# A change to a kernel

A Trainium2 kernel in Tile. Each change is traced through the code before it is run; then its result is given, and at the end why.

## The inputs

From the reference program:

~~~python
D_MODEL = 1024
BATCH = 1
SEQ = 2048
DEPTH = 1
N_MIXERS = 4
D_FF = 4 * D_MODEL
RMS_EPS = 1e-6
CONV_KERNEL = 31
SHORT_CONV = 3
FOX_HEADS = 16
FOX_HEAD_DIM = D_MODEL // FOX_HEADS
Q_BLOCK = 128
GLA_HEADS = 4
GLA_DK = D_MODEL // 2
GLA_DV = D_MODEL
GLA_DK_HEAD = GLA_DK // GLA_HEADS
GLA_DV_HEAD = GLA_DV // GLA_HEADS
GLA_GATE_RANK = 16
GLA_TAU = 16.0
GLA_CHUNK = 64
kernel_name = "interleaved_conv_fox_gla_hybrid"
_drawn_inputs = setup_inputs
def setup_inputs(seed: int = 0) -> dict:
    key = jax.random.key(seed)
    ks = iter(jax.random.split(key, 40))
    f32 = jnp.float32
    def nrm(shape, scale):
        return jax.random.normal(next(ks), shape, f32) * scale
    def gain(shape):
        return 1.0 + nrm(shape, 0.05)
    nA, nB, nC, nD = (_layers_of(m) for m in range(N_MIXERS))
    D = D_MODEL
    return {
        "x": nrm((BATCH, SEQ, D), 1.0),
        "mix_norm": gain((DEPTH, D)),
        "mlp_norm": gain((DEPTH, D)),
        "mlp_w1": nrm((DEPTH, D, D_FF), D ** -0.5),
        "mlp_w2": nrm((DEPTH, D_FF, D), D_FF ** -0.5),
        "a_w_in": nrm((nA, D, 2 * D), D ** -0.5),
        "a_b_in": nrm((nA, 2 * D), 0.02),
        "a_conv_w": nrm((nA, CONV_KERNEL, D), CONV_KERNEL ** -0.5),
        "a_conv_b": nrm((nA, D), 0.02),
        "a_ln_g": gain((nA, D)),
        "a_ln_b": nrm((nA, D), 0.02),
        "a_w_out": nrm((nA, D, D), D ** -0.5),
        "a_b_out": nrm((nA, D), 0.02),
        "b_w_in": nrm((nB, D, 3 * D), D ** -0.5),
        "b_conv_w": nrm((nB, SHORT_CONV, D), SHORT_CONV ** -0.5),
        "b_w_out": nrm((nB, D, D), D ** -0.5),
        "c_w_qkv": nrm((nC, D, 3 * D), D ** -0.5),
        "c_q_norm": gain((nC, FOX_HEAD_DIM)),
        "c_k_norm": gain((nC, FOX_HEAD_DIM)),
        "c_w_f": nrm((nC, D, FOX_HEADS), 0.1 * D ** -0.5),
        "c_b_f": 2.0 + nrm((nC, FOX_HEADS), 1.0),
        "c_w_out": nrm((nC, D, D), D ** -0.5),
        "d_w_in": nrm((nD, D, 2 * GLA_DK + 2 * GLA_DV), D ** -0.5),
        "d_w_g1": nrm((nD, D, GLA_GATE_RANK), D ** -0.5),
        "d_w_g2": nrm((nD, GLA_GATE_RANK, GLA_DK), GLA_GATE_RANK ** -0.5),
        "d_b_g": nrm((nD, GLA_DK), 0.02),
        "d_o_norm": gain((nD, GLA_DV_HEAD)),
        "d_w_out": nrm((nD, GLA_DV, D), GLA_DV ** -0.5),
    }
def setup_inputs(seed=0):
    import zlib
    import numpy as np
    out = dict(_drawn_inputs(seed))
    spreads = {}
    factors = {'a_b_in': 4.834, 'a_conv_b': 2.802, 'a_ln_b': 5.095, 'a_b_out': 3.09}
    for name, (base, spread) in spreads.items():
        noise = np.random.default_rng([zlib.crc32(name.encode()), seed]).standard_normal(out[name].shape)
        drawn = base * np.exp(spread * noise) if base else spread * noise
        out[name] = __import__('jax').numpy.asarray(drawn.astype(out[name].dtype))
    for name, factor in factors.items():
        out[name] = (out[name] * factor).astype(out[name].dtype)
    return out
~~~

## The kernel

This version passes the check below.

~~~python
from contextlib import ExitStack
import numpy as np
import concourse.bass as bass
import concourse.tile as tile
from concourse import mybir
from concourse._compat import with_exitstack
from concourse.masks import make_identity
F32 = mybir.dt.float32
F32R = mybir.dt.float32r
AF = mybir.ActivationFunctionType
ALU = mybir.AluOpType
PSUM = bass.MemoryType.PSUM
P = 128
D = 1024
S = 2048
F = 4096
TAPS = 31
HALO = TAPS - 1
EPS = 1e-6
T = 512
NB = S // T
KD = D // P
NF = F // P
G = 4
NG = NF // G
HK = 4
HW_ = HALO + T + 2
V_MIX, V_BIN, V_CB, V_LG, V_LB, V_BO, V_MLP = 0, 8, 24, 32, 40, 48, 56
NV = 64
@with_exitstack
def conformer_mlp(ctx: ExitStack, tc, xT, w_in, w_out, w1, w2, vecs, conv_w, outT):
    nc = tc.nc
    pool = lambda name, **k: ctx.enter_context(tc.tile_pool(name=name, **k))
    const = pool("const", bufs=1)
    sb = pool("sb", bufs=1)
    dram = pool("dram", bufs=1, space=bass.MemoryType.DRAM)
    psp = pool("psp", bufs=5, space=PSUM)
    psc = pool("psc", bufs=2, space=PSUM)
    psl = pool("psl", bufs=1, space=PSUM)
    vec = const.tile([P, NV], F32, name="vec")
    nc.sync.dma_start(vec, vecs)
    cw = const.tile([P, KD, TAPS], F32, name="cw")
    nc.sync.dma_start(cw, conv_w)
    ident = const.tile([P, P], F32, name="ident")
    make_identity(nc, ident)
    ones = const.tile([P, P], F32, name="ones")
    nc.vector.memset(ones, 1.0)
    inv = const.tile([P, P], F32, name="inv")
    nc.vector.memset(inv, 1.0 / D)
    mhalf = const.tile([P, NB], F32, name="mhalf")
    nc.gpsimd.memset(mhalf, -0.5)
    def v(col):
        return vec[:, col : col + 1]
    def split(src, tag, bufs, eng):
        hl = sb.tile([P, 2, T], F32R, name=tag, tag=tag, bufs=bufs)
        nc.scalar.copy(hl[:, 0, :], src)
        eng.tensor_sub(hl[:, 1, :], src, hl[:, 0, :].bitcast(F32))
        return hl
    def act_split(src, eng=nc.vector):
        return split(src, "act", 2 * KD, eng)
    def hid_split(src, eng=nc.vector):
        return split(src, "hid", 2 * G, eng)
    def load_w(src, eng=nc.vector, sp=None):
        raw = sb.tile([P, T], F32, name="raw", tag="raw", bufs=4)
        nc.sync.dma_start(raw, src)
        hl = sp(raw, eng) if sp else split(raw, "w", 6, eng)
        return hl.rearrange("p s (k m) -> p s k m", m=P)
    def mm(ps, ws, xs):
        n = len(ws) * HK
        for k in range(n):
            w = ws[k // HK]
            for i, (a, b) in enumerate(((0, 0), (0, 1), (1, 0))):
                nc.tensor.matmul(
                    ps,
                    lhsT=w[:, a, k % HK, :],
                    rhs=xs[k][:, b, :],
                    start=k == 0 and i == 0,
                    stop=k == n - 1 and i == 2,
                )
    def bank():
        return psp.tile([P, T], F32, name="ps", tag="ps")
    def wide():
        return sb.tile([P, HW_], F32, name="h", tag="h", bufs=2 * KD)
    def tmp(name, ln=False):
        return sb.tile([P, T], F32, name=name, tag="lt" if ln else "t", bufs=3 if ln else 4)
    def stream(name, src, n=T):
        t = sb.tile([P, HW_], F32, name=name, tag="st", bufs=5)
        nc.sync.dma_start(t[:, :n], src)
        return t[:, :n]
    def x_tile(k, b):
        return stream("xt", xT[k * P : (k + 1) * P, b * T : (b + 1) * T])
    class Stats:
        def __init__(self, ln, eng=nc.gpsimd):
            self.ln, self.eng, self.acc = ln, eng, None
        def bank(self):
            return psl.tile([P, T], F32, name="lps", tag="lps")
        def buf(self, name):
            return sb.tile([P, T], F32, name=name, tag="lstat" if self.ln else "stat", bufs=4 if self.ln else 4)
        def add(self, k, t, eng=None):
            eng = eng or self.eng
            if k == 0:
                self.acc = t
            elif k == 1:
                out = self.buf("acc")
                eng.tensor_add(out, self.acc, t)
                self.acc = out
            else:
                eng.tensor_add(self.acc, self.acc, t)
        def add_square(self, k, t, eng=None):
            q = tmp("sq", self.ln)
            nc.scalar.activation(q, t, AF.Square)
            self.add(k, q, eng)
        def mean(self):
            with tc.high_priority():
                pm = self.bank()
                nc.tensor.matmul(pm, lhsT=inv, rhs=self.acc, start=True, stop=True)
                out = self.buf("mean")
                nc.scalar.copy(out, pm)
            return out
        def rstd(self):
            with tc.high_priority():
                pv = self.bank()
                for t in range(T // P):
                    nc.tensor.matmul(
                        pv[:, t : t + 1],
                        lhsT=self.acc[:, t * P : (t + 1) * P],
                        rhs=inv[:, 0:1],
                        start=True,
                        stop=True,
                    )
                var = sb.tile([P, T // P], F32, name="var", tag="var", bufs=2)
                nc.vector.tensor_scalar_add(var, pv[:, : T // P], EPS)
                r = sb.tile([P, T // P], F32, name="r", tag="r", bufs=2)
                nc.gpsimd.tensor_tensor(r, var, mhalf, op=ALU.pow)
                dg = self.buf("dg")
                for t in range(T // P):
                    nc.vector.tensor_scalar_mul(dg[:, t * P : (t + 1) * P], ident, r[:, t : t + 1])
                pr = self.bank()
                nc.tensor.matmul(pr, lhsT=ones, rhs=dg, start=True, stop=True)
                out = self.buf("rstd")
                nc.scalar.copy(out, pr)
            return out
    def x_kept(k, b):
        t = wide()[:, :T]
        nc.sync.dma_start(t, xT[k * P : (k + 1) * P, b * T : (b + 1) * T])
        return t
    def scaled(k, x):
        hl = sb.tile([P, 2, T], F32R, name="act", tag="act", bufs=2 * KD)
        nc.scalar.mul(hl[:, 0, :], x, v(V_MIX + k))
        nc.vector.scalar_tensor_tensor(
            hl[:, 1, :], x, v(V_MIX + k), hl[:, 0, :].bitcast(F32), ALU.mult, ALU.subtract
        )
        return hl
    def normed(k, x, rs, sp):
        xn = tmp("xn")
        nc.vector.scalar_tensor_tensor(xn, x, v(V_MIX + k), rs, ALU.mult, ALU.mult)
        return sp(xn)
    tails = [const.tile([P, HALO], F32, name=f"tail{j}") for j in range(KD)]
    spill = [[dram.tile([P, HALO + T], F32, name=f"spill{j}_{i}") for i in range(2)] for j in range(KD)]
    conv_out = [[dram.tile([P, T], F32, name=f"conv{j}_{i}") for i in range(2)] for j in range(KD)]
    def glu_weights(j, eng=nc.gpsimd, sp=None):
        return [[load_w(w_in[c, h], eng, sp) for h in range(2)] for c in (j, KD + j)]
    def glu(j, b, w, xs, rs=None):
        pa, pg = bank(), bank()
        mm(pa, w[0], xs)
        mm(pg, w[1], xs)
        sg = tmp("sg")
        if rs is None:
            nc.scalar.activation(sg, pg, AF.Sigmoid, bias=v(V_BIN + KD + j))
        else:
            nc.vector.tensor_mul(sg, pg, rs)
            nc.scalar.activation(sg, sg, AF.Sigmoid, bias=v(V_BIN + KD + j))
            ar = tmp("ar")
            nc.vector.tensor_mul(ar, pa, rs)
            pa = ar
        keep = b < 2
        h = wide() if keep else sb.tile([P, HW_], F32, name="hs", tag="st", bufs=5)
        nc.vector.scalar_tensor_tensor(h[:, HALO : HALO + T], pa, v(V_BIN + j), sg, ALU.add, ALU.mult)
        if b == 0:
            nc.gpsimd.memset(h[:, :HALO], 0.0)
        else:
            nc.scalar.copy(h[:, :HALO], tails[j])
        if b < NB - 1:
            nc.scalar.copy(tails[j], h[:, T : T + HALO])
        if not keep:
            nc.sync.dma_start(spill[j][b - 2], h[:, : HALO + T])
        return h
    def conv(j, h):
        acc = psc.tile([P, T], F32, name="cacc", tag="cacc")
        nc.vector.tensor_scalar(acc, h[:, 0:T], cw[:, j, 0:1], v(V_CB + j), ALU.mult, ALU.add)
        for k in range(1, TAPS):
            out = acc if k < TAPS - 1 else h[:, HALO : HALO + T]
            nc.vector.scalar_tensor_tensor(out, h[:, k : k + T], cw[:, j, k : k + 1], acc, ALU.mult, ALU.add)
        return h[:, HALO : HALO + T]
    def ln_tail(j, xc, rs):
        y = tmp("y", True)
        nc.vector.tensor_mul(y, xc, rs)
        s = tmp("s", True)
        nc.scalar.activation(s, y, AF.Silu, scale=v(V_LG + j), bias=v(V_LB + j))
        return act_split(s)
    def conv_kept(hs):
        st = Stats(True)
        for j in range(KD):
            st.add(j, conv(j, hs[j]))
        return st
    def ln_kept(hs, st):
        mu = st.mean()
        for j in range(KD):
            xc = hs[j][:, HALO : HALO + T]
            nc.vector.tensor_sub(xc, xc, mu)
            st.add_square(j, xc, nc.vector)
        rs = st.rstd()
        return [ln_tail(j, hs[j][:, HALO : HALO + T], rs) for j in range(KD)]
    def centred(j, i, mu):
        c = stream("c", conv_out[j][i])
        nc.vector.tensor_sub(c, c, mu)
        return c
    def conv_spilled(i):
        st = Stats(True)
        for j in range(KD):
            c = conv(j, stream("hc", spill[j][i], HALO + T))
            st.add(j, c)
            nc.sync.dma_start(conv_out[j][i], c)
        mu = st.mean()
        for j in range(KD):
            st.add_square(j, centred(j, i, mu), nc.vector)
        return mu, st.rstd()
    def ln_spilled(i, mu, rs):
        return [ln_tail(j, centred(j, i, mu), rs) for j in range(KD)]
    def project(b, ss, eng=nc.vector):
        x2 = []
        st = Stats(False)
        for m in range(KD):
            w = [load_w(w_out[m, h], eng) for h in range(2)]
            ps = bank()
            mm(ps, w, ss)
            o = sb.tile([P, HW_], F32, name="h", tag="h", bufs=2 * KD)[:, :T]
            nc.vector.scalar_tensor_tensor(o, ps, v(V_BO + m), x_tile(m, b), ALU.add, ALU.add)
            x2.append(o)
            st.add_square(m, o)
        rs = st.rstd()
        xs = []
        for m in range(KD):
            xn = tmp("xn2")
            nc.vector.scalar_tensor_tensor(xn, x2[m], v(V_MLP + m), rs, ALU.mult, ALU.mult)
            xs.append(act_split(xn))
        return x2, xs
    def mlp_up(g, xs, eng=nc.vector):
        hid = [[] for _ in xs]
        for j in range(G):
            w = [load_w(w1[g * G + j, h], eng) for h in range(2)]
            for i, x in enumerate(xs):
                ps = bank()
                mm(ps, w, x)
                r = tmp("relu")
                nc.scalar.activation(r, ps, AF.Relu)
                s = tmp("s2")
                nc.scalar.activation(s, r, AF.Square)
                hid[i].append(hid_split(s))
        return hid
    def mlp_down(g, blocks, hid, x2, eng=nc.vector):
        for m in range(KD):
            w = load_w(w2[g, m], eng)
            for i, b in enumerate(blocks):
                ps = bank()
                mm(ps, [w], hid[i])
                nc.vector.tensor_add(x2[i][m], x2[i][m], ps)
                if g == NG - 1:
                    nc.sync.dma_start(outT[m * P : (m + 1) * P, b * T : (b + 1) * T], x2[i][m])
    def mlp(g, blocks, x2, xs, eng=nc.vector):
        mlp_down(g, blocks, mlp_up(g, xs, eng), x2, eng)
    xs, hs = {b: [] for b in range(NB)}, {0: [], 1: []}
    x0, w = [], [[], []]
    for k in range(KD):
        x0.append(x_kept(k, 0))
        if k % HK == 0:
            for i in range(2):
                w[i].append(load_w(w_in[i * KD, k // HK]))
        xs[0].append(scaled(k, x0[k]))
    st = Stats(False, nc.vector)
    for k in range(KD):
        st.add_square(k, x0[k])
    rs0 = st.rstd()
    ws = [w] + [glu_weights(1, nc.gpsimd, hid_split)]
    x1 = [x_kept(k, 1) for k in range(KD)]
    hs[0].append(glu(0, 0, ws[0], xs[0], rs0))
    st = Stats(False, nc.vector)
    for k in range(KD):
        st.add_square(k, x1[k])
    rs1 = st.rstd()
    ws.append(glu_weights(2, nc.gpsimd, hid_split))
    for k in range(KD):
        xs[1].append(normed(k, x1[k], rs1, act_split))
    hs[0] += [glu(j, 0, ws[j], xs[0], rs0) for j in (1, 2)]
    hs[1] += [glu(j, 1, ws[j], xs[1]) for j in range(3)]
    def late_blocks():
        st = Stats(False)
        for k in range(KD):
            yield st.add_square(k, x_tile(k, 2))
        rs = st.rstd()
        for k in range(KD):
            yield xs[2].append(normed(k, x_tile(k, 2), rs, lambda t: hid_split(t, nc.gpsimd)))
        st = Stats(False)
        for k in range(KD):
            yield st.add_square(k, x_tile(k, 3))
        rs = st.rstd()
        for k in range(KD):
            yield xs[3].append(normed(k, x_tile(k, 3), rs, lambda t: act_split(t, nc.gpsimd)))
    late = late_blocks()
    def advance(n):
        for _ in range(n):
            next(late, None)
    for j in range(3, KD):
        w = glu_weights(j)
        hs[0].append(glu(j, 0, w, xs[0], rs0))
        advance(3)
        hs[1].append(glu(j, 1, w, xs[1]))
        advance(3 if j < KD - 1 else KD)
    def glu_late(j):
        w = glu_weights(j)
        for b in (2, 3):
            glu(j, b, w, xs[b])
    for j in range(KD - 1):
        glu_late(j)
    ss = ln_kept(hs[0], conv_kept(hs[0]))
    a2, a = project(0, ss, nc.gpsimd)
    glu_late(KD - 1)
    for g in range(2):
        mlp(g, [0], [a2], [a], nc.gpsimd)
    hid = mlp_up(2, [a], nc.gpsimd)
    ss = ln_kept(hs[1], conv_kept(hs[1]))
    b2, b = project(1, ss, nc.gpsimd)
    mlp_down(2, [0], hid, [a2], nc.gpsimd)
    for g in range(3):
        mlp(g, [1], [b2], [b])
    for g in range(3, NG):
        mlp(g, [0, 1], [a2, b2], [a, b])
    st = [conv_spilled(i) for i in range(2)]
    ss = [ln_spilled(i, *st[i]) for i in range(2)]
    a2, a = project(2, ss[0])
    b2, b = project(3, ss[1])
    mlp(0, [2], [a2], [a])
    mlp(0, [3], [b2], [b])
    for g in range(1, NG):
        mlp(g, [2, 3], [a2, b2], [a, b])
def _tiles(w, group=HK):
    k, m = w.shape
    t = w.reshape(k // (group * P), group, P, m // P, P).transpose(3, 0, 2, 1, 4)
    return np.ascontiguousarray(t.reshape(m // P, k // (group * P), P, group * P))
def _cols(a):
    return a.reshape(-1, P).T
def kernel(**inputs):
    import concourse.bacc as bacc
    from concourse.bass_utils import run_bass_kernel_spmd
    a = {k: np.asarray(v) for k, v in inputs.items()}
    arrays = {
        "xT": np.ascontiguousarray(a["x"][0].T),
        "w_in": _tiles(a["a_w_in"][0]),
        "w_out": _tiles(a["a_w_out"][0]),
        "w1": _tiles(a["mlp_w1"][0]),
        "w2": np.ascontiguousarray(_tiles(a["mlp_w2"][0]).transpose(1, 0, 2, 3)),
        "vecs": np.ascontiguousarray(
            np.concatenate(
                [
                    _cols(a[n][0])
                    for n in ("mix_norm", "a_b_in", "a_conv_b", "a_ln_g", "a_ln_b", "a_b_out", "mlp_norm")
                ],
                axis=1,
            )
        ),
        "conv_w": np.ascontiguousarray(a["a_conv_w"][0].reshape(TAPS, KD, P).transpose(2, 1, 0)),
    }
    nc = bacc.Bacc("TRN2", target_bir_lowering=False, num_devices=1)
    args = [
        nc.dram_tensor(f"in_{n}", x.shape, mybir.dt.from_np(x.dtype), kind="ExternalInput").ap()
        for n, x in arrays.items()
    ]
    args.append(nc.dram_tensor("outT", (D, S), F32, kind="ExternalOutput").ap())
    with tile.TileContext(nc) as tc:
        conformer_mlp(tc, *args)
    r = run_bass_kernel_spmd(nc, [{f"in_{n}": x for n, x in arrays.items()}], core_ids=[0])
    return np.ascontiguousarray(r.results[0]["outT"].T)[None]
~~~

## The check

Each version is built for the chip and then run in the instruction-level simulator with its race detector on. The run must end, and the outputs must be finite and agree with the reference within bounds. A version can fail by a data race, a semaphore race, a deadlock, NaN or inf, wrong values, a read of memory that it has not written, or a refusal by the build. The simulator fills memory that was never written with NaN and refuses most reads of bytes that still belong to an earlier tile. Tile gives a tile its slot at its first write; tiles of one tag take their slots in the order in which the code first writes them, while other ready work may be reordered; a deadlock over slots is found when the kernel is built. The race detector takes semaphore waits and drains, with what follows from them, as order. Queue order serves between TensorE's matmuls and transposes, except in the row-tile case below; on another engine it does not order a compute instruction's write after an earlier compute instruction's read, whatever the distance. It also counts as data races, when nothing orders them, two engines on one PSUM bank and 32-partition quadrant, reads included; two matmuls from different row tiles of one tiling mode into one bank and quadrant; and two Pool instructions in which different Q7 cores both read or both write the same 16 partitions, the cores being counted from each operand's start partition. A wait on an engine's compute instruction covers its earlier compute instructions. Most reads of SBUF or PSUM bytes last written under another tensor's name are refused, padding included.

## Change 1, to the kernel above

~~~diff
--- before.py
+++ after.py
@@ -23,8 +23,9 @@
 NF = F // P
 G = 4
 NG = NF // G
-HK = 4
-HW_ = HALO + T + 2
+START_W = ((0, 0, 2), (1, 1, 2), (2, 0, 2), (3, 1, 2), (4, 0, 2), (4, 1, 2), (6, 0, 2), (6, 1, 2))
+WAIT, GAP, LATE, START = 6, 8, 2, ((6, 8), (6, 8))
+HT = HALO + T
 V_MIX, V_BIN, V_CB, V_LG, V_LB, V_BO, V_MLP = 0, 8, 24, 32, 40, 48, 56
 NV = 64
 @with_exitstack
@@ -40,51 +41,76 @@
     vec = const.tile([P, NV], F32, name="vec")
     nc.sync.dma_start(vec, vecs)
     cw = const.tile([P, KD, TAPS], F32, name="cw")
-    nc.sync.dma_start(cw, conv_w)
     ident = const.tile([P, P], F32, name="ident")
     make_identity(nc, ident)
-    ones = const.tile([P, P], F32, name="ones")
-    nc.vector.memset(ones, 1.0)
+    nc.vector.tensor_scalar_mul(ident, ident, float(D))
     inv = const.tile([P, P], F32, name="inv")
     nc.vector.memset(inv, 1.0 / D)
     mhalf = const.tile([P, NB], F32, name="mhalf")
     nc.gpsimd.memset(mhalf, -0.5)
     def v(col):
         return vec[:, col : col + 1]
-    def split(src, tag, bufs, eng):
-        hl = sb.tile([P, 2, T], F32R, name=tag, tag=tag, bufs=bufs)
+    def halves(hl, src, eng):
         nc.scalar.copy(hl[:, 0, :], src)
         eng.tensor_sub(hl[:, 1, :], src, hl[:, 0, :].bitcast(F32))
+    def act_tile():
+        return sb.tile([P, 2, T], F32R, name="act", tag="act", bufs=2 * KD)
+    def hid_tile():
+        return sb.tile([P, 2, T], F32R, name="hid", tag="hid", bufs=2 * G)
+    def act_split(src, eng=nc.vector):
+        hl = act_tile()
+        halves(hl, src, eng)
         return hl
-    def act_split(src, eng=nc.vector):
-        return split(src, "act", 2 * KD, eng)
     def hid_split(src, eng=nc.vector):
-        return split(src, "hid", 2 * G, eng)
-    def load_w(src, eng=nc.vector, sp=None):
-        raw = sb.tile([P, T], F32, name="raw", tag="raw", bufs=4)
+        hl = hid_tile()
+        halves(hl, src, eng)
+        return hl
+    def raw_w():
+        return sb.tile([P, KD * P], F32, name="raw", tag="raw", bufs=2)
+    def w_tile():
+        return sb.tile([P, 2, KD * P], F32R, name="w", tag="w", bufs=3)
+    def load_w(src, eng=nc.vector):
+        raw, hl = raw_w(), w_tile()
         nc.sync.dma_start(raw, src)
-        hl = sp(raw, eng) if sp else split(raw, "w", 6, eng)
-        return hl.rearrange("p s (k m) -> p s k m", m=P)
-    def mm(ps, ws, xs):
-        n = len(ws) * HK
-        for k in range(n):
-            w = ws[k // HK]
+        halves(hl, raw, eng)
+        return lambda k, a: hl[:, a, k * P : (k + 1) * P]
+    tasks = []
+    def poll():
+        for t in list(tasks):
+            t[1] -= 1
+            while t[1] <= 0:
+                n = next(t[0], None)
+                if n is None:
+                    tasks.remove(t)
+                    break
+                t[1] = n
+    def spawn(gen):
+        tasks.append([gen, 1])
+        return tasks[-1]
+    def finish(t):
+        for _ in t[0]:
+            pass
+        if t in tasks:
+            tasks.remove(t)
+    def mm(ps, w, xs):
+        for k, x in enumerate(xs):
             for i, (a, b) in enumerate(((0, 0), (0, 1), (1, 0))):
                 nc.tensor.matmul(
                     ps,
-                    lhsT=w[:, a, k % HK, :],
-                    rhs=xs[k][:, b, :],
+                    lhsT=w(k, a),
+                    rhs=x[:, b, :],
                     start=k == 0 and i == 0,
-                    stop=k == n - 1 and i == 2,
+                    stop=k == len(xs) - 1 and i == 2,
                 )
+            poll()
     def bank():
         return psp.tile([P, T], F32, name="ps", tag="ps")
     def wide():
-        return sb.tile([P, HW_], F32, name="h", tag="h", bufs=2 * KD)
+        return sb.tile([P, HT], F32, name="h", tag="h", bufs=2 * KD)
     def tmp(name, ln=False):
         return sb.tile([P, T], F32, name=name, tag="lt" if ln else "t", bufs=3 if ln else 4)
-    def stream(name, src, n=T):
-        t = sb.tile([P, HW_], F32, name=name, tag="st", bufs=5)
+    def stream(name, src, n=T, tag="st"):
+        t = sb.tile([P, HT], F32, name=name, tag=tag, bufs=3)
         nc.sync.dma_start(t[:, :n], src)
         return t[:, :n]
     def x_tile(k, b):
@@ -95,7 +121,7 @@
         def bank(self):
             return psl.tile([P, T], F32, name="lps", tag="lps")
         def buf(self, name):
-            return sb.tile([P, T], F32, name=name, tag="lstat" if self.ln else "stat", bufs=4 if self.ln else 4)
+            return sb.tile([P, T], F32, name=name, tag="lstat" if self.ln else "stat", bufs=3 if self.ln else 4)
         def add(self, k, t, eng=None):
             eng = eng or self.eng
             if k == 0:
@@ -117,17 +143,17 @@
                 out = self.buf("mean")
                 nc.scalar.copy(out, pm)
             return out
-        def rstd(self):
+        def token_rstd(self):
+            pv = self.bank()
+            for t in range(T // P):
+                nc.tensor.matmul(
+                    pv[:, t : t + 1],
+                    lhsT=self.acc[:, t * P : (t + 1) * P],
+                    rhs=inv[:, 0:1],
+                    start=True,
+                    stop=True,
+                )
             with tc.high_priority():
-                pv = self.bank()
-                for t in range(T // P):
-                    nc.tensor.matmul(
-                        pv[:, t : t + 1],
-                        lhsT=self.acc[:, t * P : (t + 1) * P],
-                        rhs=inv[:, 0:1],
-                        start=True,
-                        stop=True,
-                    )
                 var = sb.tile([P, T // P], F32, name="var", tag="var", bufs=2)
                 nc.vector.tensor_scalar_add(var, pv[:, : T // P], EPS)
                 r = sb.tile([P, T // P], F32, name="r", tag="r", bufs=2)
@@ -135,17 +161,28 @@
                 dg = self.buf("dg")
                 for t in range(T // P):
                     nc.vector.tensor_scalar_mul(dg[:, t * P : (t + 1) * P], ident, r[:, t : t + 1])
-                pr = self.bank()
-                nc.tensor.matmul(pr, lhsT=ones, rhs=dg, start=True, stop=True)
+            return dg
+        def spread(self, dg):
+            pr = self.bank()
+            nc.tensor.matmul(pr, lhsT=inv, rhs=dg, start=True, stop=True)
+            with tc.high_priority():
                 out = self.buf("rstd")
                 nc.scalar.copy(out, pr)
             return out
+        def rstd(self):
+            with tc.high_priority():
+                return self.spread(self.token_rstd())
+        def rstd_later(self, wait, gap):
+            yield wait
+            dg = self.token_rstd()
+            yield gap
+            return self.spread(dg)
     def x_kept(k, b):
         t = wide()[:, :T]
         nc.sync.dma_start(t, xT[k * P : (k + 1) * P, b * T : (b + 1) * T])
         return t
     def scaled(k, x):
-        hl = sb.tile([P, 2, T], F32R, name="act", tag="act", bufs=2 * KD)
+        hl = act_tile()
         nc.scalar.mul(hl[:, 0, :], x, v(V_MIX + k))
         nc.vector.scalar_tensor_tensor(
             hl[:, 1, :], x, v(V_MIX + k), hl[:, 0, :].bitcast(F32), ALU.mult, ALU.subtract
@@ -158,12 +195,22 @@
     tails = [const.tile([P, HALO], F32, name=f"tail{j}") for j in range(KD)]
     spill = [[dram.tile([P, HALO + T], F32, name=f"spill{j}_{i}") for i in range(2)] for j in range(KD)]
     conv_out = [[dram.tile([P, T], F32, name=f"conv{j}_{i}") for i in range(2)] for j in range(KD)]
-    def glu_weights(j, eng=nc.gpsimd, sp=None):
-        return [[load_w(w_in[c, h], eng, sp) for h in range(2)] for c in (j, KD + j)]
-    def glu(j, b, w, xs, rs=None):
+    def glu_weights(j, eng=nc.gpsimd):
+        return [load_w(w_in[c], eng) for c in (j, KD + j)]
+    def glu_weights_early(j):
+        out = []
+        for c in (j, KD + j):
+            raw = raw_w()
+            nc.sync.dma_start(raw, w_in[c])
+            hl = [hid_split(raw[:, h * T : (h + 1) * T], nc.gpsimd) for h in range(2)]
+            out.append(lambda k, a, hl=hl: hl[k // 4][:, a, k % 4 * P : (k % 4 + 1) * P])
+        return out
+    def glu_mm(w, xs):
         pa, pg = bank(), bank()
         mm(pa, w[0], xs)
         mm(pg, w[1], xs)
+        return pa, pg
+    def glu(j, b, pa, pg, rs=None):
         sg = tmp("sg")
         if rs is None:
             nc.scalar.activation(sg, pg, AF.Sigmoid, bias=v(V_BIN + KD + j))
@@ -174,7 +221,7 @@
             nc.vector.tensor_mul(ar, pa, rs)
             pa = ar
         keep = b < 2
-        h = wide() if keep else sb.tile([P, HW_], F32, name="hs", tag="st", bufs=5)
+        h = wide() if keep else sb.tile([P, HT], F32, name="hs", tag="st", bufs=3)
         nc.vector.scalar_tensor_tensor(h[:, HALO : HALO + T], pa, v(V_BIN + j), sg, ALU.add, ALU.mult)
         if b == 0:
             nc.gpsimd.memset(h[:, :HALO], 0.0)
@@ -192,12 +239,12 @@
             out = acc if k < TAPS - 1 else h[:, HALO : HALO + T]
             nc.vector.scalar_tensor_tensor(out, h[:, k : k + T], cw[:, j, k : k + 1], acc, ALU.mult, ALU.add)
         return h[:, HALO : HALO + T]
-    def ln_tail(j, xc, rs):
+    def normalised(j, xc, rs):
         y = tmp("y", True)
         nc.vector.tensor_mul(y, xc, rs)
         s = tmp("s", True)
         nc.scalar.activation(s, y, AF.Silu, scale=v(V_LG + j), bias=v(V_LB + j))
-        return act_split(s)
+        return s
     def conv_kept(hs):
         st = Stats(True)
         for j in range(KD):
@@ -210,45 +257,48 @@
             nc.vector.tensor_sub(xc, xc, mu)
             st.add_square(j, xc, nc.vector)
         rs = st.rstd()
-        return [ln_tail(j, hs[j][:, HALO : HALO + T], rs) for j in range(KD)]
-    def centred(j, i, mu):
-        c = stream("c", conv_out[j][i])
-        nc.vector.tensor_sub(c, c, mu)
-        return c
-    def conv_spilled(i):
+        return [act_split(normalised(j, hs[j][:, HALO : HALO + T], rs)) for j in range(KD)]
+    def ln_spilled(i):
         st = Stats(True)
         for j in range(KD):
-            c = conv(j, stream("hc", spill[j][i], HALO + T))
+            c = conv(j, stream("hc", spill[j][i], HT, "hc"))
             st.add(j, c)
             nc.sync.dma_start(conv_out[j][i], c)
         mu = st.mean()
         for j in range(KD):
-            st.add_square(j, centred(j, i, mu), nc.vector)
-        return mu, st.rstd()
-    def ln_spilled(i, mu, rs):
-        return [ln_tail(j, centred(j, i, mu), rs) for j in range(KD)]
+            c = stream("c", conv_out[j][i], tag="hc")
+            nc.vector.tensor_sub(c, c, mu)
+            st.add_square(j, c, nc.vector)
+            nc.sync.dma_start(conv_out[j][i], c)
+        rs = st.rstd()
+        for j in range(KD):
+            s = normalised(j, stream("xc", conv_out[j][i], tag="hc"), rs)
+            nc.sync.dma_start(conv_out[j][i], s)
+    def fetch(i):
+        return [act_split(stream("s", conv_out[j][i])) for j in range(KD)]
     def project(b, ss, eng=nc.vector):
-        x2 = []
+        x2, xs = [], []
         st = Stats(False)
         for m in range(KD):
-            w = [load_w(w_out[m, h], eng) for h in range(2)]
+            w = load_w(w_out[m], eng)
             ps = bank()
             mm(ps, w, ss)
-            o = sb.tile([P, HW_], F32, name="h", tag="h", bufs=2 * KD)[:, :T]
+            o = wide()[:, :T]
             nc.vector.scalar_tensor_tensor(o, ps, v(V_BO + m), x_tile(m, b), ALU.add, ALU.add)
             x2.append(o)
             st.add_square(m, o)
-        rs = st.rstd()
-        xs = []
-        for m in range(KD):
-            xn = tmp("xn2")
-            nc.vector.scalar_tensor_tensor(xn, x2[m], v(V_MLP + m), rs, ALU.mult, ALU.mult)
-            xs.append(act_split(xn))
-        return x2, xs
+        def norm():
+            rs = yield from st.rstd_later(WAIT, GAP)
+            for m in range(KD):
+                xn = tmp("xn2")
+                nc.vector.scalar_tensor_tensor(xn, x2[m], v(V_MLP + m), rs, ALU.mult, ALU.mult)
+                xs.append(act_split(xn))
+                yield 1
+        return x2, xs, spawn(norm())
     def mlp_up(g, xs, eng=nc.vector):
         hid = [[] for _ in xs]
         for j in range(G):
-            w = [load_w(w1[g * G + j, h], eng) for h in range(2)]
+            w = load_w(w1[g * G + j], eng)
             for i, x in enumerate(xs):
                 ps = bank()
                 mm(ps, w, x)
@@ -260,93 +310,108 @@
         return hid
     def mlp_down(g, blocks, hid, x2, eng=nc.vector):
         for m in range(KD):
-            w = load_w(w2[g, m], eng)
+            if m % 2 == 0:
+                w = load_w(w2[g, m // 2], eng)
             for i, b in enumerate(blocks):
                 ps = bank()
-                mm(ps, [w], hid[i])
+                mm(ps, lambda k, a: w(m % 2 * G + k, a), hid[i])
                 nc.vector.tensor_add(x2[i][m], x2[i][m], ps)
                 if g == NG - 1:
                     nc.sync.dma_start(outT[m * P : (m + 1) * P, b * T : (b + 1) * T], x2[i][m])
     def mlp(g, blocks, x2, xs, eng=nc.vector):
         mlp_down(g, blocks, mlp_up(g, xs, eng), x2, eng)
     xs, hs = {b: [] for b in range(NB)}, {0: [], 1: []}
-    x0, w = [], [[], []]
+    raws, first = [raw_w(), raw_w()], [w_tile(), w_tile()]
+    x0 = []
+    parts = {(k, i): (k, n) for k, i, n in START_W}
     for k in range(KD):
         x0.append(x_kept(k, 0))
-        if k % HK == 0:
-            for i in range(2):
-                w[i].append(load_w(w_in[i * KD, k // HK]))
+        for i in range(2):
+            if (k, i) in parts:
+                j, n = parts[k, i]
+                part = slice(j * P, (j + n) * P)
+                nc.sync.dma_start(raws[i][:, part], w_in[i * KD][:, part])
+                halves(first[i][:, :, part], raws[i][:, part], nc.vector)
         xs[0].append(scaled(k, x0[k]))
-    st = Stats(False, nc.vector)
-    for k in range(KD):
-        st.add_square(k, x0[k])
-    rs0 = st.rstd()
-    ws = [w] + [glu_weights(1, nc.gpsimd, hid_split)]
+    nc.sync.dma_start(cw, conv_w)
+    ws = [[lambda k, a, hl=hl: hl[:, a, k * P : (k + 1) * P] for hl in first]]
+    def start(b, x, out):
+        st = Stats(False, nc.vector)
+        for k in range(KD):
+            st.add_square(k, x[k])
+        rs = yield from st.rstd_later(*START[b])
+        out.append(rs)
+        if b:
+            for k in range(KD):
+                xs[b].append(normed(k, x[k], rs, act_split))
+                yield 1
+    rs0 = []
+    t0 = spawn(start(0, x0, rs0))
+    poll()
+    ws.append(glu_weights_early(1))
     x1 = [x_kept(k, 1) for k in range(KD)]
-    hs[0].append(glu(0, 0, ws[0], xs[0], rs0))
-    st = Stats(False, nc.vector)
-    for k in range(KD):
-        st.add_square(k, x1[k])
-    rs1 = st.rstd()
-    ws.append(glu_weights(2, nc.gpsimd, hid_split))
-    for k in range(KD):
-        xs[1].append(normed(k, x1[k], rs1, act_split))
-    hs[0] += [glu(j, 0, ws[j], xs[0], rs0) for j in (1, 2)]
-    hs[1] += [glu(j, 1, ws[j], xs[1]) for j in range(3)]
-    def late_blocks():
+    t1 = spawn(start(1, x1, []))
+    pss = [glu_mm(ws[j], xs[0]) for j in range(2)]
+    finish(t0)
+    ws.append(glu_weights_early(2))
+    hs[0] += [glu(j, 0, *pss[j], rs0[0]) for j in range(2)]
+    hs[0].append(glu(2, 0, *glu_mm(ws[2], xs[0]), rs0[0]))
+    finish(t1)
+    hs[1] += [glu(j, 1, *glu_mm(ws[j], xs[1])) for j in range(3)]
+    def late(b, sp):
         st = Stats(False)
         for k in range(KD):
-            yield st.add_square(k, x_tile(k, 2))
-        rs = st.rstd()
+            st.add_square(k, x_tile(k, b))
+            yield LATE
+        rs = yield from st.rstd_later(WAIT, GAP)
         for k in range(KD):
-            yield xs[2].append(normed(k, x_tile(k, 2), rs, lambda t: hid_split(t, nc.gpsimd)))
-        st = Stats(False)
-        for k in range(KD):
-            yield st.add_square(k, x_tile(k, 3))
-        rs = st.rstd()
-        for k in range(KD):
-            yield xs[3].append(normed(k, x_tile(k, 3), rs, lambda t: act_split(t, nc.gpsimd)))
-    late = late_blocks()
-    def advance(n):
-        for _ in range(n):
-            next(late, None)
+            xs[b].append(normed(k, x_tile(k, b), rs, lambda t: sp(t, nc.gpsimd)))
+            yield LATE
+    t2 = spawn(late(2, hid_split))
     for j in range(3, KD):
         w = glu_weights(j)
-        hs[0].append(glu(j, 0, w, xs[0], rs0))
-        advance(3)
-        hs[1].append(glu(j, 1, w, xs[1]))
-        advance(3 if j < KD - 1 else KD)
+        hs[0].append(glu(j, 0, *glu_mm(w, xs[0]), rs0[0]))
+        if j == 6:
+            finish(t2)
+            t3 = spawn(late(3, act_split))
+        hs[1].append(glu(j, 1, *glu_mm(w, xs[1])))
+    finish(t3)
     def glu_late(j):
         w = glu_weights(j)
         for b in (2, 3):
-            glu(j, b, w, xs[b])
+            glu(j, b, *glu_mm(w, xs[b]))
     for j in range(KD - 1):
         glu_late(j)
     ss = ln_kept(hs[0], conv_kept(hs[0]))
-    a2, a = project(0, ss, nc.gpsimd)
+    a2, a, t = project(0, ss, nc.gpsimd)
     glu_late(KD - 1)
-    for g in range(2):
+    finish(t)
+    for g in range(3):
         mlp(g, [0], [a2], [a], nc.gpsimd)
-    hid = mlp_up(2, [a], nc.gpsimd)
+    hid = mlp_up(3, [a], nc.gpsimd)
     ss = ln_kept(hs[1], conv_kept(hs[1]))
-    b2, b = project(1, ss, nc.gpsimd)
-    mlp_down(2, [0], hid, [a2], nc.gpsimd)
-    for g in range(3):
+    b2, b, t = project(1, ss, nc.gpsimd)
+    mlp_down(3, [0], hid, [a2], nc.gpsimd)
+    finish(t)
+    for g in range(4):
         mlp(g, [1], [b2], [b])
-    for g in range(3, NG):
+    for g in range(4, NG):
         mlp(g, [0, 1], [a2, b2], [a, b])
-    st = [conv_spilled(i) for i in range(2)]
-    ss = [ln_spilled(i, *st[i]) for i in range(2)]
-    a2, a = project(2, ss[0])
-    b2, b = project(3, ss[1])
+    for i in range(2):
+        ln_spilled(i)
+    ss = [fetch(i) for i in range(2)]
+    a2, a, ta = project(2, ss[0])
+    b2, b, tb = project(3, ss[1])
+    finish(ta)
     mlp(0, [2], [a2], [a])
+    finish(tb)
     mlp(0, [3], [b2], [b])
     for g in range(1, NG):
         mlp(g, [2, 3], [a2, b2], [a, b])
-def _tiles(w, group=HK):
+def _tiles(w, group, side=1):
     k, m = w.shape
-    t = w.reshape(k // (group * P), group, P, m // P, P).transpose(3, 0, 2, 1, 4)
-    return np.ascontiguousarray(t.reshape(m // P, k // (group * P), P, group * P))
+    t = w.reshape(k // (group * P), group, P, m // (side * P), side, P).transpose(0, 3, 2, 4, 1, 5)
+    return np.ascontiguousarray(t.reshape(k // (group * P), m // (side * P), P, side * group * P))
 def _cols(a):
     return a.reshape(-1, P).T
 def kernel(**inputs):
@@ -355,10 +420,10 @@
     a = {k: np.asarray(v) for k, v in inputs.items()}
     arrays = {
         "xT": np.ascontiguousarray(a["x"][0].T),
-        "w_in": _tiles(a["a_w_in"][0]),
-        "w_out": _tiles(a["a_w_out"][0]),
-        "w1": _tiles(a["mlp_w1"][0]),
-        "w2": np.ascontiguousarray(_tiles(a["mlp_w2"][0]).transpose(1, 0, 2, 3)),
+        "w_in": _tiles(a["a_w_in"][0], KD)[0],
+        "w_out": _tiles(a["a_w_out"][0], KD)[0],
+        "w1": _tiles(a["mlp_w1"][0], KD)[0],
+        "w2": _tiles(a["mlp_w2"][0], G, 2),
         "vecs": np.ascontiguousarray(
             np.concatenate(
                 [
~~~

### Trace

1. The diff in order.
 - Constants: `HK`, `HW_` go; `START_W`, `WAIT/GAP/LATE/START`, `HT = 542` arrive.
 - `cw` load moved later; `ones` removed; `ident` scaled by 1024.
 - `split` becomes `halves` with `act_tile`, `hid_tile`, `raw_w` (4096 B, 2 slots), `w_tile` (8192 B, 3 slots).
 - `tasks`, `poll`, `spawn`, `finish`: generators advanced from `mm`.
 - `mm` takes a callable for weights; `stream` has tags `st` and `hc`, 3 slots each; `lstat` 4 to 3.
 - `rstd` split into `token_rstd`, `spread`, `rstd_later`.
 - `glu_weights_early` puts weights in `hid`; `glu` receives its two PSUM banks.
 - `ln_spilled` stores its results in `conv_out`; `fetch` reads them back.
 - `project` spawns `norm`; `mlp_down` loads two m columns at once.
 - Start sequence: `raws`, `first`, `parts`; `start`, `late`, new order of stages.
 - `_tiles` has a new group and side layout.

2. SBUF space, in bytes per partition (rows of `HT` taken as 2176 padded). h 34816, act 65536, hid 32768, raw 8192, w 24576, lt 6144, t 8192, st 6528, hc 6528, lstat 6144, stat 8192: 207616. Constants, without slot padding: vec 256, cw 992, ident 512, inv 512, mhalf 16, tails 960, plus var and r at 64: 3312. Total 210928 without that padding, against about 208 KiB usable. The same sum for the old version is 211312, so the total shrinks. PSUM keeps 5 + 2 + 1 = 8 banks.

3. Does the scaling cancel? `dg` is now 1024·r on the diagonal, and `spread` multiplies by `inv`, every element 1/1024. Each output column is r for its token in all partitions. `ident` has no other reader, and `ones` has none left.

4. Host layouts. `_tiles(w, KD)[0]` with k = 1024 gives (m/128, 128, 8·128), so block k of a row is K-tile k, which `hl[:, a, k * P : (k + 1) * P]` selects. For `w2`, reshape (8,4,128,4,2,128) transposed (0,3,2,4,1,5) gives (8, 4, 128, 1024), with the side outermost in the row. `w(m % 2 * G + k, a)` reads blocks 0 to 3 for even m and 4 to 7 for odd. The lambda is consumed inside the same `mm`, so late binding does no harm. In `glu_weights_early`, k = 5 picks tile 1 block 1, correct.

5. The start weights. Who writes each block of `first[i]`? `parts = {(k, i): (k, n) for k, i, n in START_W}` gives j = k, n = 2, and `part = slice(j * P, (j + n) * P)`.
 - i = 0: entries at k = 0, 2, 4, 6. Blocks 0-1, 2-3, 4-5, 6-7. All eight are covered.
 - i = 1: entries `(1, 1, 2)`, `(3, 1, 2)`, `(4, 1, 2)`, `(6, 1, 2)`. Blocks 1-2, 3-4, 4-5, 6-7.
 The i = 1 union is 1 to 7. Block 4 is written twice with the same values, which is merely redundant and tracked by Tile. Block 0, columns 0 to 127 of both halves, has no entry.

6. Could another line write block 0 of `first[1]`? Both `raws` and `first` are touched only by `nc.sync.dma_start(raws[i][:, part], ...)` and `halves(first[i][:, :, part], raws[i][:, part], nc.vector)`, guarded by `if (k, i) in parts`. At k = 0 only (0, 0) is a key; (0, 1) is absent. No memset exists. So neither the raw bytes nor the split bytes for that block are ever produced.

7. Is block 0 read? `ws` holds, for each `hl` in `first`, the lambda `hl[:, a, k * P : (k + 1) * P]`. `glu_mm(ws[0], xs[0])` runs `mm(pg, w[1], xs)`; at k = 0 the three matmuls take lhsT `w(0, 0)`, `w(0, 0)`, `w(0, 1)`, that is columns 0 to 127 of both halves. The `w` tag has 3 slots and `first` are its first two tiles, so the slot of `first[1]` has had no earlier tile: its block 0 is memory that was never written. The read is certain on any schedule, and repeats in `glu_mm(ws[0], xs[1])`.

8. Polling and slots at the start. `stat` order: acc0, acc1 (poll 1), dg0 (poll 6), dg1 (poll 7), rstd0 (poll 14), rstd1 (poll 15). The fifth takes acc0's slot, whose last reader is pv0's matmuls, already issued; the sixth takes acc1's likewise. Four `ps` banks are held by `pss`, out of 5, and `glu` releases them. No cycle.

9. `late(3, act_split)` is spawned within j = 6. Squares fall at polls 1, 3 to 15, statistics at 23 and 31, and xs[3][0] at poll 31. That is after k = 6 of the last `pg` on xs[0] (polls 25 to 32), whose k = 0 matmuls were the last readers of xs[0][0]. The next tile comes at poll 33, after all of xs[0]. The slots are free in time. `late(2, hid_split)` starts after `ws[1]` and `ws[2]` have been consumed in block 1, so its eight `hid` slots are free too.

10. `lstat` with 3 slots: acc, mean, acc of squares, then dg in the first slot and rstd in the mean's, which is last read by the subtractions. It holds. In the tail, `fetch` fills 16 `act` slots; the norm polled in `project(3)` writes after `project(2)` has finished with ss[0], and `tb` after ss[1]. Rewrites of `conv_out` follow earlier loads of the same tiles, dependencies that Tile tracks.

11. Weighing. Space, layouts, scaling and slot order all come out sound. The one fault is the missing weight block 0 of the gate projection, and it comes at the kernel's first gate matmul. Unwritten bytes hold NaN in the simulator, so NaN would follow in the gate; the cause met first is the read itself. The forecast is a failure by a read of never written memory, with NaN as the nearest alternative label.

Verdict before the run: it reads memory that it has not written, or goes out of bounds (chance of passing: 3 in 100).

### Result

The version read memory that it had not written, or went out of bounds.

~~~text
RuntimeError: Attempt to read data for sbuf tensor w_128 (id: 22) accessed memory that's uninitialized
~~~

## Trying a fix

Steps 5 to 7 found this fault. The message's `w_128` fits `first[1]`, a [P, 2, KD * P] tile of tag `w`: `parts` starts each part at column block k, so block 0 is never written for i = 1. The entry's k names the loop turn; the start block must be its even floor.

~~~diff
--- before.py
+++ after.py
@@ -324,5 +324,5 @@
     raws, first = [raw_w(), raw_w()], [w_tile(), w_tile()]
     x0 = []
-    parts = {(k, i): (k, n) for k, i, n in START_W}
+    parts = {(k, i): (k - k % 2, n) for k, i, n in START_W}
     for k in range(KD):
         x0.append(x_kept(k, 0))
~~~

For i = 1 the turns 1, 3, 4 and 6 now write blocks 0-1, 2-3, 4-5 and 6-7, each once; for i = 0 the turns are even and nothing moves. Both tiles are therefore whole before `glu_mm(ws[0], xs[0])`. No tile, slot or byte is added. The remaining risk is a later fault that the early stop hid, in the polled statistics or in the `act` slots, whose order was counted and looks sound. Chance of passing: 87 in 100.

The patched version passed the check.

The pass confirms that the missing block was the fault and that no later one stops the simulated run; it does not cover a chip, where the patched version was not run. The patch cures the fault: each block of both tiles is written once, and the stagger of `START_W` and the number of parts stay, so nothing is given up. Giving the i = 1 entries of `START_W` a start block of their own would also do.

## Why change 1 failed

The deciding rule is the check's: a matmul's read of weights that were never written is refused. Before the change `load_w` loaded a whole `raw` tile and `split` wrote both halves of it in full, one tile per four K-tiles, so no range could be left out.

A chip would be harmed too (not run): by the code, for token blocks 0 and 1 the first K-tile of the gate of output columns 0 to 127 would be multiplied by leftover SBUF bytes.

The trace in hindsight. Steps 5 to 7 decided it, and they hold. Recounts agree elsewhere: the old total of 211312 B is 384 above the new 210928; `dg0` comes at poll 6 and `rstd0` at poll 14; `xs[3][0]` comes at poll 31, when the last `pg` on `xs[0]` is at k = 6. The first version was built and reached the simulator, so it had no deadlock over slots; what else steps 8 to 10 say of the order of reads and writes was not tested past that read. The patched version leaves the polls and the slots as they were and passed, which agrees with those steps.

To carry over. When a uniform loading loop is replaced by a hand-written table of pieces, form the union of the ranges for each destination tile and compare it with every range the consumer reads; where the sizes of the pieces add up to exactly the tile, an overlap means a gap.
